# A change to a kernel

A Trainium2 kernel in Tile. Each change is traced through the code before it is run; then its result is given, and at the end why.

## The inputs

From the reference program:

~~~python
D_MODEL = 1024
BATCH = 1
SEQ = 2048
DEPTH = 1
DEC_BATCH = 8
DEC_SEQ = 1
PAST_LEN = 8192
PAGE_SIZE = 128
HEAD_DIM = 64
ATT_HEADS = 8
KV_HEADS = 4
GROUP = ATT_HEADS // KV_HEADS
ATT_WIDTH = ATT_HEADS * HEAD_DIM
KV_WIDTH = KV_HEADS * HEAD_DIM
IDX_HEADS = 8
IDX_DIM = 32
TOPK = 256
POOL_WINDOWS = (2, 4, 8, 16)
N_POOL_GROUPS = 4
POOL_GROUP_DIM = 64
POOL_WIDTH = N_POOL_GROUPS * POOL_GROUP_DIM
POOL_STATE = 15
MEM_HEADS = 4
MEM_WIDTH = MEM_HEADS * HEAD_DIM
N_MEM = 256
MIX_WIDTH = ATT_WIDTH + POOL_WIDTH + MEM_WIDTH
D_FF = 2816
CONV_WIDTH = 3
NUM_BUCKETS = 32
MAX_DISTANCE = 2048
QB = 128
EPS = 1e-6
IN_SIZES = (ATT_WIDTH, KV_WIDTH, KV_WIDTH, IDX_HEADS * IDX_DIM, IDX_DIM, IDX_HEADS, POOL_WIDTH, MEM_WIDTH)
N_IN = sum(IN_SIZES)
kernel_name = 'hymba_dsa_pool_memory_decoder_step'
~~~

The reference program's inputs, by name, type and shape:

~~~text
x_prompt: float32 [1, 2048, 1024]
x_sample: float32 [8, 1, 1024]
mem_prompt: float32 [1, 256, 1024]
cache_k: float32 [1, 640, 128, 4, 64]
cache_v: float32 [1, 640, 128, 4, 64]
cache_idx_k: float32 [1, 640, 128, 32]
cache_mem_k: float32 [1, 8, 256, 4, 64]
cache_mem_v: float32 [1, 8, 256, 4, 64]
state_pool: float32 [1, 8, 15, 256]
state_conv: float32 [1, 8, 2, 5632]
page_table: int32 [8, 64]
rel_bias: float32 [32, 8]
norm1_g: float32 [1, 1024]
w_in: float32 [1, 1024, 1832]
q_norm_g: float32 [1, 64]
k_norm_g: float32 [1, 64]
mem_norm_g: float32 [1, 1024]
w_mem_kv: float32 [1, 1024, 512]
mq_norm_g: float32 [1, 64]
mk_norm_g: float32 [1, 64]
w_pool: float32 [1, 4, 64, 64]
pool_scale: float32 [1, 256]
w_out: float32 [1, 1024, 1024]
norm2_g: float32 [1, 1024]
w_up: float32 [1, 1024, 5632]
conv_w: float32 [1, 3, 5632]
conv_b: float32 [1, 5632]
w_down: float32 [1, 2816, 1024]
~~~

## The kernel

This version passes the check below. Parts that the changes do not touch are left out, as marked.

~~~python
import math
from contextlib import ExitStack
import numpy as np
import concourse.bass as bass
import concourse.tile as tile
from concourse import mybir
from concourse._compat import with_exitstack
F32 = mybir.dt.float32
F32R = mybir.dt.float32r
BF = mybir.dt.bfloat16
I32 = mybir.dt.int32
U32 = mybir.dt.uint32
AF = mybir.ActivationFunctionType
OP = mybir.AluOpType
AX = mybir.AxisListType
PSUM = bass.MemoryType.PSUM
DRAM = bass.MemoryType.DRAM
EPS = 1e-6
BIG = 2.0 ** 100
FMAX = float(np.finfo(np.float32).max)
TQ = 128
S = 2048
NB = S // TQ
D = 1024
KC = D // 128
NS = 8
HD = 64
FF = 2816
NF = FF // 128
TABW = 2176
MAGIC = float(0x5F3759DF)
TGT = 252.5
ITERS = 9
GROUPS = (((2, 3, 4, 5), (9, 8, 7, 6)), ((10, 11, 12), (15, 14, 13)))
COLS = [b for g in GROUPS for half in g for b in half]
def search_consts():
    from statistics import NormalDist
    nd = NormalDist()
    o = np.zeros((128, 5, len(COLS)), np.float32)
    for j, b in enumerate(COLS):
        for p in range(128):
            n = b * TQ + p + 1
            z = nd.inv_cdf(1.0 - TGT / n)
            lo, hi = z - 0.8, z + 0.8
            o[p, :, j] = z, lo, hi, n * (1.0 - nd.cdf(lo)) - TGT, n * (1.0 - nd.cdf(hi)) - TGT
    return o
def consts():
    return {"onehot": bias_onehot(), "search": search_consts()}
def bias_onehot():
    d = np.arange(2048)
    large = 16 + np.floor(np.log(np.maximum(d, 1) / 16.0) / math.log(128.0) * 16.0 + 1e-9).astype(np.int64)
    b = np.where(d < 16, d, np.minimum(large, 31))
    o = np.zeros((32, TABW), np.float32)
    o[b, 2047 - d] = 1.0
    return o
@with_exitstack
def tile_decoder(ctx, tc, I, O, C, dbg=None, upto=99):
# ... lines 58 to 61 left out
    def pool(name, bufs=1, side="left", stack=ctx, **kw):
        if "space" not in kw:
            kw["reuse_waits"] = "tile"
        return stack.enter_context(tc.tile_pool(name=name, bufs=bufs, side=side, **kw))
# ... lines 66 to 68 left out
    ident = cst.tile([128, 128], F32, name="ident")
# ... lines 70 to 72 left out
    flip = cst.tile([128, 128], F32, name="flip")
# ... lines 74 to 76 left out
    negJ = cst.tile([128, 128], BF, name="negJ")
    nc.vector.tensor_scalar(negJ, flip, -BIG, None, op0=OP.mult)
    comb = cst.tile([128, 2, 128], F32, name="comb")
# ... lines 80 to 84 left out
    lom = cst.tile([128, 1], F32, name="lom")
    his = cst.tile([128, 1], F32, name="his")
# ... lines 87 to 89 left out
    vcol = cst.tile([128, 32], F32, name="vcol")
    convc = cst.tile([128, 4, NF * 2], F32, name="convc")
    with tc.tile_pool(name="vps", bufs=1, space=PSUM) as vps, tc.tile_pool(name="vsb", bufs=1) as vsb:
        vrow = vsb.tile([128, 128], F32, name="vrow")
# ... lines 94 to 99 left out
        for nm in ("q_norm_g", "mq_norm_g"):
# ... lines 101 to 103 left out
        pv = vps.tile([128, 128], F32, name="pv")
        nc.tensor.transpose(pv, vrow, ident)
        nc.vector.tensor_copy(vcol, pv[:, 0:32])
        crow = vsb.tile([NF * 2, 4, 128], F32, name="crow")
# ... lines 108 to 110 left out
        pc = vps.tile([128, 4, NF * 2], F32, name="pc")
# ... lines 112 to 118 left out
    qg8 = cst.tile([128, 2], F32, name="qg8")
    nc.vector.tensor_scalar(qg8, vcol[:, 26:28], HD ** -0.5, None, op0=OP.mult)
    def bcast_rows(dst, src, n, p=128):
        dma(dst, bass.AP(tensor=src.tensor, offset=src.offset, ap=[[0, p], [1, n]]))
    kgb = cst.tile([128, 64], F32, name="kgb")
    bcast_rows(kgb, I["k_norm_g"], 64)
    mkgb = cst.tile([128, 64], F32, name="mkgb")
    bcast_rows(mkgb, I["mk_norm_g"], 64)
    tab_d = dram.tile([8, TABW], F32, name="tab_d")
    btab_d = dram.tile([2048, 8], F32, name="btab_d")
    qh_d = dram.tile([4, 128, S], F32, name="qh_d")
    ql_d = dram.tile([4, 128, S], F32, name="ql_d")
    mqh_d = dram.tile([2, 128, S], F32, name="mqh_d")
    mql_d = dram.tile([2, 128, S], F32, name="mql_d")
    mix_d = dram.tile([8, 128, S], F32, name="mix_d")
    x1_d = dram.tile([S + NS, D], F32, name="x1_d")
    hh_d = dram.tile([KC, 128, S + NS], F32, name="hh_d")
    hl_d = dram.tile([KC, 128, S + NS], F32, name="hl_d")
    snew_d = dram.tile([NS, 1], F32, name="snew_d")
    nflag_d = dram.tile([NS, 1], F32, name="nflag_d")
    crow_d = dram.tile([512, 132], F32, name="crow_d")
    s_iq_d = dram.tile([NS, 256], F32, name="s_iq_d")
    s_B_d = dram.tile([NS, 296], F32, name="s_B_d")
    s_mq_d = dram.tile([NS, 256], F32, name="s_mq_d")
    s_q_d = dram.tile([NS, 512], F32, name="s_q_d")
    with tc.tile_pool(name="bps", bufs=2, space=PSUM) as bps, tc.tile_pool(name="bsb", bufs=1) as bsb:
        oh = bsb.tile([32, TABW], F32, name="oh")
        dma(oh, C["onehot"])
        rb = bsb.tile([32, 8], F32, name="rb")
        dma(rb, I["rel_bias"])
        tsb = bsb.tile([8, TABW], F32, name="tsb")
        for c0 in range(0, TABW, 512):
            n = min(512, TABW - c0)
            p = bps.tile([8, 512], F32, name="ptab")
# ... lines 153 to 155 left out
        p = bps.tile([128, 16, 8], F32, name="pbt")
        for c in range(16):
            nc.tensor.matmul(p[:, c, :], oh[:, 128 * c:128 * c + 128], rb, start=True, stop=True)
        bsbt = bsb.tile([128, 16, 8], F32, name="bsbt")
        nc.vector.tensor_copy(bsbt, p)
        dma(btab_d.rearrange("(c p) h -> p c h", p=128), bsbt)
    def rsqrt(ss, p, n, scale, eng=None):
        v = eng or nc.vector
        x = small.tile([128, n], F32, name=f"rsx{n}", bufs=2)
        y = small.tile([128, n], F32, name=f"rsy{n}", bufs=2)
        a = small.tile([128, n], F32, name=f"rsa{n}", bufs=2)
# ... lines 167 to 173 left out
        return y
    def split_psum(ps, hi, lo):
        nc.scalar.activation(hi, ps, AF.Copy)
        nc.vector.tensor_tensor(lo, ps, hi.bitcast(F32), op=OP.subtract)
    def split_w(pool_, raw, hi, lo, g):
        nc.scalar.activation(hi, raw, AF.Copy, scale=g)
        nc.vector.scalar_tensor_tensor(lo, raw, g, hi.bitcast(F32), op0=OP.mult, op1=OP.subtract)
# ... lines 181 to 183 left out
    def load_x_T(b, xpool, xps, sq=None):
        p = TQ if b < NB else NS
        xt = xpool.tile([128, D], F32, name="xt")
        dma(xt[:p], xp[b * TQ:b * TQ + TQ] if b < NB else xs)
        if sq is not None:
            junk = xpool.tile([128, D], mybir.dt.uint8, name="xjunk", bufs=1)
            nc.scalar.activation(junk[:p], xt[:p], AF.Square, accum_out=sq[:p])
        xh, xl = [], []
        for half in range(2):
            xh.append(xpool.tile([128, 4, 128], F32R, name="xh", bufs=3))
            xl.append(xpool.tile([128, 4, 128], F32R, name="xl", bufs=2))
            px = xps.tile([128, 4, 128], F32, name="tp")
# ... lines 196 to 199 left out
        return p, lambda k: xh[k // 4][:, k % 4, :p], lambda k: xl[k // 4][:, k % 4, :p]
    def project(p, xh, xl, outs):
        for k in range(KC):
            for ps, wh, wl in outs:
                nc.tensor.matmul(ps, xh(k), wh(k), start=(k == 0), stop=False)
                nc.tensor.matmul(ps, xh(k), wl(k), start=False, stop=False)
            for ps, wh, wl in outs:
                nc.tensor.matmul(ps, xl(k), wh(k), start=False, stop=(k == KC - 1))
    def head_rms(ps, p, nh, rst, wp, tag):
        sq = wp.tile([128, 8 if tag in "qk" else nh, HD], F32, name="hsq", bufs=1)[:, :nh]
        nc.scalar.activation(sq[:p], ps, AF.Square, scale=rst)
        ss = small.tile([128, nh], F32, name=f"{tag}ss")
        nc.vector.tensor_reduce(ss[:p], sq[:p], axis=AX.X, op=OP.add)
        y = rsqrt(ss[:p], p, nh, 1.0 / HD)
        nc.vector.tensor_scalar(y, y, rst, None, op0=OP.mult)
        o = wp.tile([128, nh, HD], F32, name=f"{tag}n", bufs=1 if nh > 4 else 2)
        nc.vector.tensor_tensor(o[:p], ps, y[:, :, None].to_broadcast([p, nh, HD]), op=OP.mult)
        return o
    rst = cst.tile([128, NB + 1], F32, name="rst")
    keep = pool("keep")
    s_mix = keep.tile([128, 8, NS], F32, name="s_mix")
    wpool = keep.tile([128, 2, 128], F32, name="wpool")
# ... lines 222 to 225 left out
    sgain = keep.tile([NS, 2, HD], F32, name="sgain")
# ... lines 227 to 232 left out
    sc = {b: scp.tile([128, (b + 1) * TQ], F32, name=f"sc{b}") for b in COLS}
    tp_ = pool("tp_", side="right", stack=scst)
    srch = tp_.tile([128, 5, nb], F32, name="srch")
    dma(srch, C["search"])
    ssum = tp_.tile([128, 2, nb], F32, name="ssum")
    nc.vector.memset(ssum, 0.0)
    ssq = tp_.tile([128, nb], F32, name="ssq")
    junkA = tp_.tile([128, S], mybir.dt.uint8, name="junkA")
    junkD = tp_.tile([128, S], mybir.dt.uint8, name="junkD")
    with ExitStack() as st:
# ... lines 243 to 245 left out
        NA = 552
        HA = NA // 2
        wAh = ap_.tile([128, KC, NA], F32R, name="wAh")
        wAl = ap_.tile([128, KC, NA], F32R, name="wAl")
        for k in range(KC):
            for c in range(0, NA, HA):
                raw = ap2.tile([128, HA], F32, name="wraw")
                dma(raw, w_in[k * 128:k * 128 + 128, 1024 + c:1024 + c + HA])
                split_w(ap2, raw, wAh[:, k, c:c + HA], wAl[:, k, c:c + HA], g1(k))
        wrec = ap_.tile([128, 2, 16], F32, name="wrec")
        nc.gpsimd.iota(wrec, pattern=[[0, 2], [1, 16]], base=1, channel_multiplier=0,
                       allow_small_or_imprecise_dtypes=True)
        wlast = ap_.tile([128, 2, 1], F32, name="wlast")
# ... lines 259 to 263 left out
        ikst = ap_.tile([128, S], F32R, name="ikst")
        uT = None
        def windows(u, n, name):
            w = 15 + n
            a = ap_.tile([128, 2, w], F32, name=name + "a")
            c = ap_.tile([128, 2, w], F32, name=name + "b")
            G = nc.gpsimd.tensor_tensor
            G(a[:, :, 1:w], u[:, :, 1:w], u[:, :, 0:w - 1], op=OP.add)
            G(c[:, :, 3:w], a[:, :, 3:w], a[:, :, 1:w - 2], op=OP.add)
            nc.gpsimd.tensor_copy(a[64:128, 0, 15:w], c[64:128, 0, 15:w])
            G(a[:, 1, 7:w], c[:, 1, 7:w], c[:, 1, 3:w - 4], op=OP.add)
            G(c[:, 1, 15:w], a[:, 1, 15:w], a[:, 1, 7:w - 8], op=OP.add)
            nc.gpsimd.tensor_copy(a[64:128, 1, 15:w], c[64:128, 1, 15:w])
            return a[:, :, 15:w]
        def pool_map(u, n, first, name, put):
            s = windows(u, n, name)
            z = ap_.tile([128, 2, n], F32, name=name + "z")
# ... lines 281 to 286 left out
            for c in range(2):
                pp = aps.tile([128, 512], F32, name="pj")
                nc.tensor.matmul(pp[:, :n], wpool[:, c, :], z[:, c, :], start=True, stop=True)
                put(c, pp[:, :n])
        for b in range(NB + 1):
            sq = small.tile([128, 1], F32, name="xsq")
# ... lines 293 to 296 left out
            pA = aps.tile([128, HA], F32, name="pj")
            pB = aps.tile([128, HA], F32, name="pj")
            project(p, xh, xl, [(pA[:p], lambda k: wAh[:, k, 0:HA], lambda k: wAl[:, k, 0:HA]),
                                (pB[:p], lambda k: wAh[:, k, HA:], lambda k: wAl[:, k, HA:])])
            z = ap2.tile([128, NA], F32, name="zA")
# ... lines 302 to 312 left out
            pt = aps.tile([128, 2, 128], F32, name="tp")
            for j in range(2):
                nc.tensor.transpose(pt[:, j, :], z[:, 296 + 128 * j:424 + 128 * j], ident)
            if b % 2 == 0:
                old, uT = uT, ap2.tile([128, 2, 15 + 256], F32, name="uT")
# ... lines 318 to 323 left out
            if b % 2 == 1:
                t0 = q0 - 128
                def put(c, ps):
                    o = ap2.tile([128, 256], F32, name="po")
                    nc.scalar.activation(o, ps, AF.Copy, scale=psc(c))
                    dma(mix_d[4 + c, :, t0:t0 + 256], o)
                pool_map(uT, 256, b == 1, "pw", put)
            ikd = ap2.tile([128, 4, 32], F32, name="ikd")
            nc.gpsimd.tensor_copy(ikd, z[:, None, 256:288].to_broadcast([128, 4, 32]))
            pt = aps.tile([128, 2, 128], F32, name="tp")
# ... lines 334 to 339 left out
            iws = small.tile([128, 8], F32, name="iws")
            nc.vector.tensor_scalar(iws, z[:, 288:296], 8 ** -0.5, None, op0=OP.mult)
            iqst = []
            for half in range(2):
                iqd = ap2.tile([128, 4, 4, 32], F32, name="iqd")
                src = z[:, 128 * half:128 * half + 128].rearrange("p (h o d) -> p h o d", o=1, d=32)
                nc.gpsimd.tensor_copy(iqd, src.to_broadcast([128, 4, 4, 32]))
                pt = aps.tile([128, 4, 128], F32, name="tp")
                for j in range(4):
                    nc.tensor.transpose(pt[:, j, :], iqd[:, j], ident)
                dst = ap2.tile([128, 4, 128], F32R, name="iqst", bufs=3)
# ... lines 351 to 353 left out
            N = (b + 1) * TQ
            ng = (N + 1023) // 1024
            G = N // ng
# ... lines 357 to 359 left out
            for h in range(8):
                for g in range(ng):
                    ps = aps.tile([128, 1024], F32, name="isc")
# ... lines 363 to 366 left out
                    rl = ap2.tile([128, 1024], F32, name="rl", bufs=3)
# ... lines 368 to 386 left out
    with ExitStack() as st:
# ... lines 388 to 390 left out
        wBh = bp.tile([128, KC, 1280], F32R, name="wBh")
        wBl = bp.tile([128, KC, 1280], F32R, name="wBl")
        for k in range(KC):
            for c in range(0, 1280, 256):
                raw = bp2.tile([128, 256], F32, name="wraw")
# ... lines 396 to 398 left out
        for b in range(NB + 1):
            p, xh, xl = load_x_T(b, bp2, bps)
            rs = rst[:p, b:b + 1]
            z = bp2.tile([128, 20, HD], F32, name="zB")
            zf = z.rearrange("p h d -> p (h d)")
            pq = [bps.tile([128, 512], F32, name="pj", bufs=3) for _ in range(3)]
# ... lines 405 to 410 left out
            ss = small.tile([128, 16], F32, name="hss")
            for i in range(2):
                sq = bp2.tile([128, 8, HD], F32, name="hsq", bufs=1)
# ... lines 414 to 430 left out
            pt = bps.tile([128, 4, 128], F32, name="tp")
            for j in range(4):
                nc.tensor.matmul(pt[:, j, :], zf[:, 128 * j:128 * j + 128], flip, start=True, stop=True)
            qh = bp2.tile([128, 4, 128], F32R, name="qh", bufs=1)
            ql = bp2.tile([128, 4, 128], F32R, name="ql", bufs=1)
# ... lines 436 to 439 left out
            pt = bps.tile([128, 2, 128], F32, name="tp")
            for j in range(2):
                nc.tensor.transpose(pt[:, j, :], zf[:, 768 + 128 * j:896 + 128 * j], ident)
            mqh = bp2.tile([128, 2, 128], F32R, name="mqh", bufs=1)
            mql = bp2.tile([128, 2, 128], F32R, name="mql", bufs=1)
# ... lines 445 to 452 left out
    kst = kvp.tile([128, 4, S], F32R, name="kst")
    nsel = [kvp.tile([128, (b + 1) * TQ], BF, name=f"nsel{b}") for b in range(NB)]
    tps = pool("tps", side="right", stack=scst, space=PSUM)
    tq = pool("tq", bufs=2, side="right", stack=scst)
    V = nc.vector
# ... lines 458 to 461 left out
    ones = tp_.tile([128, 1], F32, name="ones")
    V.memset(ones, 1.0)
    i8 = tp_.tile([128, 8], F32, name="i8")
    nc.gpsimd.iota(i8, pattern=[[1, 8]], base=1, channel_multiplier=0, allow_small_or_imprecise_dtypes=True)
    def choose(gi):
        cd, ca = GROUPS[gi]
        blocks = list(cd) + list(ca)
        n, nd = len(blocks), len(cd)
        j0 = COLS.index(blocks[0])
        sl = slice(j0, j0 + n)
        T = lambda nm, dt=F32, k=None: tp_.tile([128, n] if k is None else [128, k, n], dt, name=f"{nm}{gi}")
        rn, hn = T("rn"), T("hn")
        for i, b in enumerate(blocks):
            V.memset(rn[:, i:i + 1], 1.0 / ((b + 1) * TQ))
            V.memset(hn[:, i:i + 1], (b + 1) * TQ / 2.0 - TGT)
        mean, var, sd, a = T("mean"), T("var"), T("sd"), T("a")
        V.tensor_tensor(mean, ssum[:, 0, sl], ssum[:, 1, sl], op=OP.add)
        V.tensor_tensor(mean, mean, rn, op=OP.mult)
        V.tensor_tensor(var, ssq[:, sl], rn, op=OP.mult)
        V.tensor_tensor(a, mean, mean, op=OP.mult)
        V.tensor_tensor(var, var, a, op=OP.subtract)
        V.tensor_scalar(var, var, 1e-20, None, op0=OP.max)
        V.tensor_scalar(sd.bitcast(I32), var.bitcast(I32), -0.5, MAGIC, op0=OP.mult, op1=OP.add)
        for _ in range(2):
            V.tensor_tensor(a, var, sd, op=OP.mult)
            V.scalar_tensor_tensor(a, a, -0.5, sd, op0=OP.mult, op1=OP.mult)
            V.scalar_tensor_tensor(sd, a, 1.5, sd, op0=OP.add, op1=OP.mult)
        V.tensor_tensor(sd, sd, var, op=OP.mult)
        cur, lo, hi, df = T("cur", k=2), T("lo", k=2), T("hi", k=2), T("df", k=2)
        for t, z in ((cur, 0), (lo, 1), (hi, 2)):
            V.tensor_tensor(t[:, 0], srch[:, z, sl], sd, op=OP.mult)
            V.tensor_tensor(t[:, 0], t[:, 0], mean, op=OP.add)
        V.tensor_copy(lo[:, 1], srch[:, 3, sl])
        V.tensor_copy(hi[:, 1], srch[:, 4, sl])
        nT, cnt, g, pg, ng_, png, nok = T("nT"), T("cnt"), T("g"), T("pg"), T("ng"), T("png"), T("nok")
        V.memset(pg, 0.0)
        V.memset(png, 0.0)
        th, r = cur[:, 0], cur[:, 1]
        for it in range(ITERS):
            V.tensor_scalar(nT[:, nd:], th[:, nd:], -1.0, None, op0=OP.mult)
            for i, b in enumerate(blocks):
                N = (b + 1) * TQ
# ... lines 504 to 528 left out
            V.tensor_scalar(nok, nok, 3.6 ** 2, None, op0=OP.is_gt)
            V.copy_predicated(th, nok.bitcast(I32), a)
            g, pg, ng_, png = pg, g, png, ng_
        V.tensor_scalar(r, r, -1.0, 256.0 - TGT, op0=OP.mult, op1=OP.add)
        keep8 = tp_.tile([128, n, 8], F32, name=f"keep{gi}")
        V.tensor_tensor(keep8, r[:, :, None].to_broadcast([128, n, 8]), i8[:, None, :].to_broadcast([128, n, 8]), op=OP.is_ge)
        V.tensor_scalar(keep8, keep8, 2.0, -1.0, op0=OP.mult, op1=OP.add)
        V.tensor_scalar(keep8, keep8, FMAX, None, op0=OP.mult)
        for i, b in enumerate(blocks):
            N = (b + 1) * TQ
            tm = tq.tile([128, S], F32, name="tm")[:, :N]
            V.tensor_scalar(tm, sc[b], th[:, i:i + 1], -FMAX, op0=OP.is_ge, op1=OP.mult)
            nc.gpsimd.tensor_tensor(tm, tm, sc[b], op=OP.add)
            m8 = tp_.tile([128, 8], F32, name="m8", bufs=2)
# ... lines 543 to 547 left out
        V.tensor_tensor(a, cnt, nT, op=OP.not_equal)
        bad = tp_.tile([128, 1], F32, name=f"bad{gi}")
        V.tensor_reduce(bad, a, axis=AX.X, op=OP.max)
        pf = tps.tile([1, 1], F32, name="pf")
        nc.tensor.matmul(pf, bad, ones, start=True, stop=True)
        fi = tp_.tile([1, 1], I32, name=f"fi{gi}")
        V.tensor_copy(fi, pf)
        rv = nc.values_load(fi[0:1, 0:1], engines=[mybir.EngineType.DVE], min_val=0, max_val=128)
        kp, pb, msk, cand = T("kp", I32), T("pb", I32), T("msk", I32), T("cand", I32)
        with tc.If(rv > 0):
            def count(thr, op):
                for i, b in enumerate(blocks):
                    V.tensor_scalar(junkD[:, :(b + 1) * TQ], sc[b], thr(i), 0.0, op0=op, op1=OP.add,
                                    accum_out=cnt[:, i:i + 1])
# ... lines 562 to 574 left out
            for i, b in enumerate(blocks):
                N = (b + 1) * TQ
                v = thr[:, i:i + 1]
                for c in range(0, N, 1024):
                    w = min(1024, N - c)
                    x = sc[b][:, c:c + w]
                    eq = tq.tile([128, S], F32, name="tm")
                    rk = tq.tile([128, S], F32, name="tm")
                    V.tensor_scalar(eq[:, :w], x, v, None, op0=OP.is_equal)
                    V.tensor_tensor_scan(rk[:, :w], ones.to_broadcast([128, w]), eq[:, :w],
                                         g[:, i:i + 1] if c else 0.0, op0=OP.mult, op1=OP.add)
                    V.tensor_copy(g[:, i:i + 1], rk[:, w - 1:w])
                    V.scalar_tensor_tensor(eq[:, :w], rk[:, :w], cnt[:, i:i + 1], eq[:, :w], op0=OP.is_lt, op1=OP.mult)
                    V.scalar_tensor_tensor(nsel[b][:, c:c + w], x, v, eq[:, :w], op0=OP.is_le, op1=OP.subtract)
    for gi in range(len(GROUPS)):
        choose(gi)
    with ExitStack() as st:
        kp2 = pool("kp2", bufs=2, stack=st)
        kps = pool("kps", bufs=2, stack=st, space=PSUM)
        for b in range(0, NB, 2):
            kr = kp2.tile([128, 2, 256], F32, name="kr")
            dma(kr, k_p[0, 0, b * TQ:b * TQ + 256].rearrange("(c p) h d -> p c (h d)", p=128))
            pt = kps.tile([128, 2, 2, 128], F32, name="ktp")
# ... lines 598 to 605 left out
    if "nsel" in dbg:
        with tc.tile_pool(name="dbgp", bufs=1) as dp:
            for b in range(NB):
                t = dp.tile([128, S], F32, name="dbgt")
# ... lines 610 to 617 left out
    mkst = mkp.tile([128, 4, 256], F32R, name="mkst")
    mvst = mkp.tile([128, 2, 4, 128], F32R, name="mvst")
    with ExitStack() as st:
        mp = pool("mp", bufs=1, stack=st)
        mps = pool("mps", bufs=2, stack=st, space=PSUM)
        mw = mp.tile([128, KC, 512], F32, name="mw")
# ... lines 624 to 626 left out
        for m in range(2):
            xt = mp.tile([128, D], F32, name="mxt")
            dma(xt, I["mem_prompt"][0, m * 128:m * 128 + 128])
            sq = small.tile([128, 1], F32, name="msq")
            junk = mp.tile([128, D], BF, name="mjunk")
            nc.scalar.activation(junk, xt, AF.Square, accum_out=sq)
            mr = rsqrt(sq, 128, 1, 1.0 / D)
            xT = mp.tile([128, KC, 128], F32, name="mxT")
            for half in range(2):
                px = mps.tile([128, 4, 128], F32, name="mtp")
# ... lines 637 to 640 left out
            pk = mps.tile([128, 512], F32, name="mpk")
# ... lines 642 to 646 left out
            mv = mp.tile([128, 4, HD], F32, name="mv", bufs=2)
# ... lines 648 to 651 left out
            pt = mps.tile([128, 2, 128], F32, name="mtp")
# ... lines 653 to 658 left out
    with ExitStack() as st:
        mp = pool("mp2", bufs=2, stack=st)
        mps = pool("mps2", bufs=1, stack=st, space=PSUM)
        for b2 in range(NB // 2):
            q0 = b2 * 256
            qa = mp.tile([128, 4, 256], F32R, name="mqa", bufs=1)
            qb = mp.tile([128, 4, 256], F32R, name="mqb", bufs=1)
# ... lines 666 to 671 left out
            for i in range(2):
                s4 = mps.tile([128, 4, 256], F32, name="ms4")
# ... lines 674 to 676 left out
                mx = small.tile([128, 4], F32, name="mmx")
                nc.vector.tensor_reduce(mx, s4, axis=AX.X, op=OP.max)
                nc.vector.tensor_scalar(mx, mx, -1.0, None, op0=OP.mult)
                e = mp.tile([128, 4, 256], F32, name="me")
                sm = small.tile([128, 4], F32, name="msm")
# ... lines 682 to 687 left out
            for h in range(4):
                pt = mps.tile([128, 2, 256], F32, name="mpt", bufs=2)
# ... lines 690 to 692 left out
                ph = mp.tile([128, 2, 256], F32R, name="mph")
                pl = mp.tile([128, 2, 256], F32R, name="mpl")
                split_psum(pt, ph, pl)
                px = mps.tile([128, 256], F32, name="mpx")
# ... lines 697 to 699 left out
                x = mp.tile([128, 256], F32, name="mx")
                nc.scalar.activation(x, px, AF.Copy)
                xs_.append(x)
                if h % 2:
                    po = mps.tile([128, 256], F32, name="mpo")
                    for j in range(2):
                        nc.tensor.matmul(po, comb[:, j, :], xs_[h - 1 + j], start=(j == 0), stop=(j == 1))
                    o = mp.tile([128, 256], F32, name="mo")
# ... lines 708 to 712 left out
    vst = vpp.tile([128, NB, 4, 128], F32R, name="vst")
    with tc.tile_pool(name="vrp", bufs=2) as vrp:
        for q in range(4):
            vr = vrp.tile([128, 4, 4, HD], F32, name="vr")
# ... lines 717 to 720 left out
    with ExitStack() as st:
# ... lines 722 to 724 left out
        for g in range(4):
            R = []
            for j in range(2):
                r = rp.tile([128, S], F32, name="R")
# ... lines 729 to 731 left out
            for b in range(NB):
                q0 = b * TQ
                if b % 2 == 0:
                    qa = wp.tile([128, 2, 256], F32R, name="qa")
                    qb = wp.tile([128, 2, 256], F32R, name="qb")
# ... lines 737 to 741 left out
                N = (b + 1) * TQ
                ng = (N + 1023) // 1024
                G = N // ng
# ... lines 745 to 747 left out
                for j in range(2):
                    t = wp.tile([128, S], F32, name="t", bufs=4)
                    mx = small.tile([128, 2], F32, name="amx")
                    sm = small.tile([128, 1], F32, name="asm")
                    for i in range(ng):
                        ps = wps.tile([128, 1024], F32, name="as")
# ... lines 754 to 772 left out
                px = wps.tile([128, 256], F32, name="ax", bufs=1)
                for k in range(0, b + 1, 2):
                    kk = min(2, b + 1 - k)
                    pt = wps.tile([128, 2, 256], F32, name="apt")
# ... lines 777 to 779 left out
                    ph = wp.tile([128, 2, 256], F32R, name="ph", bufs=3)
                    pl = wp.tile([128, 2, 256], F32R, name="pl", bufs=3)
# ... lines 782 to 785 left out
                x = wp.tile([128, 2, 128], F32, name="x")
                nc.scalar.activation(x, px.rearrange("p (j t) -> p j t", j=2)[:, :, ::-1], AF.Copy)
                po = wps.tile([128, 128], F32, name="apo", bufs=1)
                for j in range(2):
                    nc.tensor.matmul(po, comb[:, j, :], x[:, j, :], start=(j == 0), stop=(j == 1))
                o = wp.tile([128, 128], F32, name="ao")
# ... lines 792 to 799 left out
    with ExitStack() as st:
# ... lines 801 to 804 left out
        V = nc.vector
        pti = sp.tile([128, 4], I32, name="pti")
        pt_ = I["page_table"]
        dma(pti, bass.AP(tensor=pt_.tensor, offset=pt_.offset, ap=[[1, 128], [128, 4]]))
        ptf = sp.tile([128, 4], F32, name="ptf")
        V.tensor_copy(ptf, pti)
        gidx = sp.tile([128, 4, 4], I32, name="gidx")
        for q in range(4):
            V.tensor_scalar(gidx[:, :, q], ptf, 4.0, float(q), op0=OP.mult, op1=OP.add)
        iqr = sp.tile([64, 32], F32, name="iqr")
        dma(iqr, s_iq_d.rearrange("b (h d) -> (b h) d", d=32))
        iqd = sp.tile([64, 4, 32], F32, name="siqd")
        V.tensor_copy(iqd, iqr[:, None, :].to_broadcast([64, 4, 32]))
        pz = sps.tile([128, 512], F32, name="sa")
        nc.tensor.transpose(pz[:, 0:64], iqd, ident[:64, :64])
        Z = sp.tile([128, 4, 128], F32, name="Z")
# ... lines 821 to 825 left out
        wB = sp.tile([128, 4, 8], F32, name="wB")
# ... lines 827 to 831 left out
        sS = sp.tile([128, 4, 129], F32, name="sS")
        V.memset(sS[:, :, 128:129], -FMAX)
        iq8 = sp.tile([NS, 8, 32], F32, name="iq8")
        dma(iq8, s_iq_d.rearrange("b (h d) -> b h d", d=32))
        B8 = sp.tile([NS, 296], F32, name="B8")
        dma(B8, s_B_d)
        V.tensor_tensor(iq8, iq8, B8[:, None, 0:32].to_broadcast([NS, 8, 32]), op=OP.mult)
        sn = sp.tile([NS, 8], F32, name="sn")
        V.tensor_reduce(sn, iq8, axis=AX.X, op=OP.add)
        V.tensor_scalar(sn, sn, 32 ** -0.5, 0.0, op0=OP.mult, op1=OP.max)
        V.scalar_tensor_tensor(sn, sn, 8 ** -0.5, B8[:, 32:40], op0=OP.mult, op1=OP.mult)
        sn1 = sp.tile([NS, 1], F32, name="sn1")
        V.tensor_reduce(sn1, sn, axis=AX.X, op=OP.add)
# ... lines 845 to 849 left out
        for c in range(4):
            for q in range(4):
                G = sp2.tile([128, 1024], F32, name="G", bufs=3)
                nc.gpsimd.indirect_dma_start(out=G, out_offset=None, in_=ckv,
                                             in_offset=bass.IndirectOffsetOnAxis(ap=gidx[:, c, q:q + 1].bitcast(U32), axis=0))
                for u in range(2):
                    pt = sps.tile([128, 4, 128], F32, name="sa")
                    for i in range(4):
                        nc.tensor.transpose(pt[:, i, :], G[:, u * 512 + i * 128:u * 512 + i * 128 + 128], ident)
                    Tg = sp2.tile([128, 4, 128], F32, name="Tg")
                    V.tensor_copy(Tg, pt)
                    pss = sps.tile([128, 4, 128], F32, name="sb")
                    for i in range(4):
                        nc.tensor.matmul(pss[:, i, :], Tg[:, i, :], Z[:, c, :], start=True, stop=True)
                    rl = sp2.tile([128, 4, 32], F32, name="srl")
# ... lines 865 to 870 left out
        bones = sp.tile([128, 128], F32, name="bones")
# ... lines 872 to 874 left out
        tri = sp.tile([128, 128], F32, name="tri")
        nc.gpsimd.affine_select(tri, bones, pattern=[[1, 128]], compare_op=OP.is_gt, fill=0.0, base=0,
                                channel_multiplier=-1)
        ge = sp.tile([128, 4, 129], F32, name="ge")
        cn = sp.tile([128, 4], F32, name="scn")
        kp, pb, msk, cand = (sp.tile([128, 4], I32, name=n) for n in ("skp", "spb", "smsk", "scand"))
        def total(thr, op):
            V.tensor_tensor(ge, sS, thr[:, :, None].to_broadcast([128, 4, 129]), op=op)
            V.tensor_reduce(cn, ge, axis=AX.X, op=OP.add)
            p = sps.tile([128, 512], F32, name="sb")
            nc.tensor.matmul(p[:, 0:4], bones, cn, start=True, stop=True)
            return p[:, 0:4]
        V.memset(cand, 0)
        V.tensor_scalar(kp, total(cand.bitcast(F32), OP.is_ge), 255.5, None, op0=OP.is_lt)
        V.tensor_scalar(pb, kp, 31, None, op0=OP.logical_shift_left)
        V.tensor_scalar(msk, pb, 31, 0x7FFFFFFF, op0=OP.arith_shift_right, op1=OP.bitwise_and)
# ... lines 891 to 894 left out
        V.tensor_tensor(cand, pb, msk, op=OP.bitwise_xor)
        thr = cand.bitcast(F32)
        m = sp.tile([128, 4], F32, name="sm")
        V.tensor_scalar(m, total(thr, OP.is_gt), -1.0, 256.5, op0=OP.mult, op1=OP.add)
        eq = sp.tile([128, 4, 129], F32, name="seq")
        V.tensor_tensor(eq, sS, thr[:, :, None].to_broadcast([128, 4, 129]), op=OP.is_equal)
        cs = sp.tile([128, 4, 132], F32, name="scs")
        on = sp.tile([128, 1], F32, name="son")
        V.memset(on, 1.0)
        def prefix(src):
            for c in range(4):
                V.tensor_tensor_scan(cs[:, c, 0:129], on.to_broadcast([128, 129]), src[:, c, :], 0.0, op0=OP.mult, op1=OP.add)
            V.tensor_copy(cn, cs[:, :, 128])
            p = sps.tile([128, 512], F32, name="sb")
            nc.tensor.matmul(p[:, 0:4], tri, cn, start=True, stop=True)
            return p[:, 0:4]
        V.tensor_tensor(m, m, prefix(eq), op=OP.subtract)
        for c in range(4):
            V.scalar_tensor_tensor(eq[:, c, :], cs[:, c, 0:129], m[:, c:c + 1], eq[:, c, :], op0=OP.is_lt, op1=OP.mult)
        V.tensor_tensor(ge, ge, eq, op=OP.add)
        off = sp.tile([128, 4], F32, name="soff")
# ... lines 916 to 921 left out
        po = sps.tile([128, 4, 128], F32, name="sa")
        for c in range(4):
            nc.tensor.matmul(po[:, c, :], off[:, c:c + 1].to_broadcast([128, 128]), ident, start=True, stop=True)
        slot = sp.tile([128, 2], F32, name="slot")
        nc.gpsimd.iota(slot, pattern=[[128, 2]], base=0, channel_multiplier=1, allow_small_or_imprecise_dtypes=True)
        page = sp.tile([128, 2, NS], F32, name="page")
        rk = sp.tile([128, 2, NS], F32, name="srk")
        pov = po.rearrange("p c (e g) -> p (c e) g", e=2)
        le = sp.tile([128, NS, 64], F32, name="sle")
# ... lines 931 to 937 left out
        ib = sp.tile([128, NS], F32, name="ib")
        nc.gpsimd.iota(ib, pattern=[[64, NS]], base=0, channel_multiplier=0, allow_small_or_imprecise_dtypes=True)
        ci_ = sp.tile([128, 2, NS], I32, name="ci_")
        V.tensor_tensor(ci_, page, ib[:, None, :].to_broadcast([128, 2, NS]), op=OP.add)
        keyf = sp.tile([128, 2, NS], F32, name="keyf")
        phys = sp.tile([128, 2, NS], F32, name="phys")
        for u in range(2):
            for b in range(NS):
                cr = sp2.tile([128, 132], F32, name="cr", bufs=4)
# ... lines 947 to 951 left out
        isnew = sp.tile([128, 2, NS], F32, name="isnew")
        V.tensor_scalar(isnew, keyf, 127.5, -BIG, op0=OP.is_gt, op1=OP.mult)
        fi = sp.tile([128, 2, NS], F32, name="fi")
        V.tensor_scalar(fi, keyf, 127.0, None, op0=OP.min)
        row = sp.tile([128, 2, NS], I32, name="row")
        V.scalar_tensor_tensor(row, phys, 128.0, fi, op0=OP.mult, op1=OP.add)
        bi = sp.tile([128, 2, NS], I32, name="bi")
        V.scalar_tensor_tensor(fi, page, 128.0, keyf, op0=OP.mult, op1=OP.add)
        V.tensor_scalar(fi, fi, float(past - 2047), 0.0, op0=OP.subtract, op1=OP.max)
        V.tensor_scalar(bi, fi, 2047.0, None, op0=OP.min)
        kf = I["cache_k"][0].rearrange("n k h d -> (n k) (h d)")
        vf = I["cache_v"][0].rearrange("n k h d -> (n k) (h d)")
        L = sp.tile([128, 2, NS, 8], F32, name="L")
        Lb = sp.tile([128, 2, NS, 8], F32, name="Lb")
        Vg = sp.tile([128, NS, 2, 256], F32, name="Vg")
        for b in range(NS):
            qb = sp2.tile([128, 4, 2, HD], F32, name="sqb")
            src = s_q_d[b:b + 1, :]
            dma(qb.rearrange("p a j d -> p (a j d)"), bass.AP(tensor=src.tensor, offset=src.offset, ap=[[0, 128], [1, 512]]))
            for u in range(2):
                ix = lambda t: bass.IndirectOffsetOnAxis(ap=t[:, u, b:b + 1].bitcast(U32), axis=0)
                Kg = sp2.tile([128, 4, HD], F32, name="Kg")
# ... lines 974 to 976 left out
                for j in range(2):
                    pr = sp2.tile([128, 4, HD], F32, name="spr")
                    V.tensor_tensor(pr, Kg, qb[:, :, j, :], op=OP.mult)
                    V.tensor_reduce(L[:, u, b, j::2], pr, axis=AX.X, op=OP.add)
        V.tensor_tensor(L, L, Lb, op=OP.add)
        V.tensor_tensor(L, L, isnew[:, :, :, None].to_broadcast([128, 2, NS, 8]), op=OP.add)
        q64 = sp.tile([64, HD], F32, name="q64")
        dma(q64, s_q_d.rearrange("b (h d) -> (b h) d", d=HD))
        k64 = sp.tile([64, HD], F32, name="k64")
        dma(k64, bass.AP(tensor=k_s.tensor, offset=k_s.offset, ap=[[HD, 32], [0, 2], [1, HD]]))
        nf = sp.tile([64, 1], F32, name="nf")
        dma(nf, bass.AP(tensor=nflag_d.tensor, offset=nflag_d[:, :].offset, ap=[[1, NS], [0, 8], [1, 1]]))
        nbias = sp.tile([64, 1], F32, name="nbias")
        src = btab_d[2047:2048, :]
        dma(nbias, bass.AP(tensor=src.tensor, offset=src.offset, ap=[[0, NS], [1, 8], [1, 1]]))
        V.tensor_tensor(q64, q64, k64, op=OP.mult)
        ln = sp.tile([64, 1], F32, name="ln")
        V.tensor_reduce(ln, q64, axis=AX.X, op=OP.add)
        V.tensor_tensor(ln, ln, nbias, op=OP.add)
        V.tensor_scalar(nf, nf, 1.0, BIG, op0=OP.subtract, op1=OP.mult)
        V.tensor_tensor(ln, ln, nf, op=OP.add)
        def soft(Lt, n, w, nh):
            mx = sp.tile([n, 1], F32, name="smx")
            V.tensor_reduce(mx, Lt, axis=AX.X, op=OP.max)
            V.tensor_scalar(mx, mx, -1.0, None, op0=OP.mult)
            su = sp.tile([n, 1], F32, name="ssu")
            nc.scalar.activation(Lt, Lt, AF.Exp, bias=mx, accum_out=su)
            V.reciprocal(su, su)
            V.tensor_scalar(Lt, Lt, su, None, op0=OP.mult)
        def to_rows(L_, nh, name, w):
            n = NS * nh
            p = sps.tile([128, 512], F32, name="sa")
            for u in range(2):
                nc.tensor.transpose(p[:n, u * 128:u * 128 + 128], L_[:, u].rearrange("p b h -> p (b h)"), ident)
            Lt = sp.tile([n, w], F32, name=name)
            V.tensor_copy(Lt[:, 0:256], p[:n, 0:256])
            return Lt
        def to_slots(Lt, nh, name):
            n = NS * nh
            p = sps.tile([128, 512], F32, name="sa")
            for u in range(2):
                nc.tensor.transpose(p[:, u * n:u * n + n], Lt[:, u * 128:u * 128 + 128], ident[:n, :n])
            P = sp.tile([128, 2, NS, nh], F32, name=name)
            V.tensor_copy(P.rearrange("p u b h -> p (u b h)"), p[:, 0:2 * n])
            return P
# ... lines 1022 to 1024 left out
        PT = to_slots(Lt, 8, "PT")
        pr = sps.tile([128, 512], F32, name="sb")
        nc.tensor.transpose(pr[:1, 0:64], Lt[:, 256:257], ident[:64, :64])
        prow = sp.tile([1, 64], F32, name="prow")
        V.tensor_copy(prow, pr[:1, 0:64])
        vrow_ = sp.tile([1, NS * 256], F32, name="vnew")
        dma(vrow_, v_s.rearrange("l b t h d -> l (b t h d)"))
        pO = sps.tile([64, NS, 4, 2], F32, name="so", bufs=1)
# ... lines 1033 to 1042 left out
        L4 = sp.tile([128, 2, NS, 4], F32, name="L4")
        Vm = sp.tile([128, NS, 2, 256], F32, name="Vg")
        for b in range(NS):
            qb = sp2.tile([128, 4, HD], F32, name="smqb")
            src = s_mq_d[b:b + 1, :]
            dma(qb.rearrange("p a d -> p (a d)"), bass.AP(tensor=src.tensor, offset=src.offset, ap=[[0, 128], [1, 256]]))
            Km = sp2.tile([128, 2, 4, HD], F32, name="Km")
# ... lines 1050 to 1056 left out
        PM = to_slots(Lm, 4, "PM")
        pM = sps.tile([64, NS, 4], F32, name="so", bufs=1)
# ... lines 1059 to 1065 left out
        sr = sp.tile([120, 256], F32, name="sr")
        dma(sr, I["state_pool"][0].rearrange("b t c -> (b t) c"))
        ue = sp.tile([128, 2, NS, 16], F32, name="ue")
        pu = sps.tile([128, 512], F32, name="sa")
# ... lines 1070 to 1074 left out
        z = sp.tile([128, 2, NS], F32, name="sz")
# ... lines 1076 to 1079 left out
        pz = sps.tile([128, 512], F32, name="sb")
# ... lines 1081 to 1085 left out
    with ExitStack() as st:
# ... lines 1087 to 1089 left out
        woh = op_.tile([128, KC, D], F32R, name="woh")
        wol = op_.tile([128, KC, D], F32R, name="wol")
        for k in range(KC):
            raw = ow.tile([128, D], F32, name="oraw")
            dma(raw, I["w_out"][0, k * 128:k * 128 + 128])
            split_psum(raw, woh[:, k, :], wol[:, k, :])
        for b in range(NB + 1):
            p = TQ if b < NB else NS
            q0 = b * TQ
            if b < NB:
                mt = ow.tile([128, KC, 128], F32, name="mt")
# ... lines 1101 to 1103 left out
            mh = ow.tile([128, KC, 128], F32R, name="mh")
            ml = ow.tile([128, KC, 128], F32R, name="ml")
            split_psum(mt, mh[:, :, :p], ml[:, :, :p])
            xt = ow.tile([128, D], F32, name="oxt")
            dma(xt[:p], xp[q0:q0 + TQ] if b < NB else xs)
            py = ops.tile([128, D], F32, name="opy")
# ... lines 1110 to 1117 left out
            x1 = ow.tile([128, D], F32, name="x1")
            nc.vector.tensor_tensor(x1[:p], py[:p], xt[:p], op=OP.add)
            dma(x1_d[q0:q0 + p], x1[:p])
            sq = small.tile([128, 1], F32, name="osq")
            hn = ow.tile([128, D], F32, name="hn")
# ... lines 1123 to 1125 left out
            hh = ow.tile([128, KC, 128], F32R, name="hh")
            hl = ow.tile([128, KC, 128], F32R, name="hl")
            for half in range(2):
                ph = ops.tile([128, 4, 128], F32, name="oph")
# ... lines 1130 to 1140 left out
    NG = 2
    with ExitStack() as st:
        fp = pool("fp", stack=st)
        cw = lambda j, c: convc[:, j, c:c + 1]
        scb = fp.tile([128, NS, 2 * NF], F32, name="scb")
        with tc.tile_pool(name="sv", bufs=1) as sv, tc.tile_pool(name="svps", bufs=2, space=PSUM) as svps:
            scv = sv.tile([128, NS, 2, 2 * NF], F32, name="scv")
# ... lines 1148 to 1150 left out
            for r0 in range(0, nrow, 128):
                n = min(128, nrow - r0)
                srow = sv.tile([128, 128], F32, name="srow", bufs=2)
                dma(srow[:n], flat[r0:r0 + n])
                pt = svps.tile([128, 128], F32, name="svt")
                nc.tensor.transpose(pt[:, :n], srow[:n], ident[:n, :n])
                nc.vector.tensor_copy(svf[:, r0:r0 + n], pt[:, :n])
            sct = sv.tile([128, NS, 2 * NF], F32, name="sct")
# ... lines 1159 to 1167 left out
        ups = fp.tile([128, NS, 2 * NF], F32, name="ups")
        upp = fp.tile([128, 2, 2 * NF], F32, name="upp")
        bounds = [0, 768, 1408, 2048]
        for ci in range(3):
# ... lines 1172 to 1175 left out
            C = 2 + n + ns
            n0 = (C // 2 + 1) // 2 * 2
            o = 512 - n0
            hh = fp.tile([128, KC, 776], F32R, name="fhh")
            hl = fp.tile([128, KC, 776], F32R, name="fhl")
# ... lines 1181 to 1188 left out
            for r0, p in blocks:
                y = fp.tile([128, D], F32, name="yacc", bufs=7)
# ... lines 1191 to 1193 left out
            for f in range(NF):
                wr = f2.tile([128, KC, 2, 128], F32, name="wr")
# ... lines 1196 to 1198 left out
                uh = f2.tile([128, KC, 2, 128], F32R, name="uh")
                ul = f2.tile([128, KC, 2, 128], F32R, name="ul")
                for k in range(KC):
                    split_w(f2, wr[:, k], uh[:, k], ul[:, k], g2(k))
                dr = f2.tile([128, D], F32, name="dr")
                dma(dr, I["w_down"][0, f * 128:f * 128 + 128])
                dh = f3.tile([128, D], F32R, name="dh")
                dl = f3.tile([128, D], F32R, name="dl")
                split_psum(dr, dh, dl)
                ct = []
                for j in range(2):
                    fc = j * NF + f
                    pu = fps.tile([128, 1024], F32, name="upg" if j == 0 else "upv")
# ... lines 1212 to 1217 left out
                    c_ = f2.tile([128, 768], F32, name=f"ct{j}")
# ... lines 1219 to 1233 left out
                ah = f3.tile([128, 768], F32R, name="ah")
                al = f3.tile([128, 768], F32R, name="al")
                split_psum(ct[0][:, :m], ah[:, :m], al[:, :m])
                acts.append((ah, al, dh, dl))
                if len(acts) == NG or f == NF - 1:
                    for (r0, p), y in zip(blocks, yacc):
                        py = fps.tile([128, D], F32, name="py", bufs=2)
# ... lines 1241 to 1256 left out
        pt = fps.tile([128, 1024], F32, name="upg")
        nc.tensor.transpose(pt[:4 * NF, 0:128], upp, ident)
        o = fp.tile([128, 128], F32, name="cpo")
        nc.vector.tensor_copy(o[:4 * NF], pt[:4 * NF, 0:128])
        dma(conv_p[0, 0].rearrange("j (f c) -> (j f) c", c=128), o[:4 * NF])
        for q in range(4):
            pt = fps.tile([128, 1024], F32, name="upg")
            nc.tensor.transpose(pt[:4 * NF, 0:128], ups[:, 2 * q:2 * q + 2, :], ident)
            o = fp.tile([128, 128], F32, name="cpo")
# ... lines 1266 to 1268 left out
_INS = ["x_prompt", "x_sample", "mem_prompt", "cache_k", "cache_v", "cache_idx_k", "cache_mem_k", "cache_mem_v",
# ... lines 1270 to 1272 left out
_OUTS = [(1, 2048, 1024), (8, 1, 1024), (1, 1, 2048, 4, 64), (1, 1, 2048, 4, 64), (1, 1, 2048, 32), (1, 1, 15, 256),
         (1, 1, 2, 5632), (1, 1, 256, 4, 64), (1, 1, 256, 4, 64), (1, 8, 1, 4, 64), (1, 8, 1, 4, 64), (1, 8, 1, 32),
         (1, 8, 15, 256), (1, 8, 2, 5632)]
def kernel(**inputs):
# ... lines 1277 to 1280 left out
    for name in _INS:
        a = np.ascontiguousarray(inputs[name])
        arrays[f"in_{name}_dram"] = a
        ins[name] = nc.dram_tensor(f"in_{name}_dram", a.shape, mybir.dt.from_np(a.dtype), kind="ExternalInput").ap()
    cs = {}
    for name, a in consts().items():
        arrays[f"in_{name}_dram"] = a
        cs[name] = nc.dram_tensor(f"in_{name}_dram", a.shape, F32, kind="ExternalInput").ap()
    outs = [nc.dram_tensor(f"out_{i}_dram", s, F32, kind="ExternalOutput").ap() for i, s in enumerate(_OUTS)]
    with tile.TileContext(nc) as tc:
        tile_decoder(tc, ins, outs, cs)
    r = run_bass_kernel_spmd(nc, [arrays], core_ids=[0])
    return tuple(r.results[0][f"out_{i}_dram"] for i in range(len(_OUTS)))
~~~

## The check

Each version is built for the chip and then run in the instruction-level simulator with its race detector on. The run must end, and the outputs must be finite and agree with the reference within bounds. A version can fail by a data race, a semaphore race, a deadlock, NaN or inf, wrong values, a read of memory that it has not written, or a refusal by the build. The simulator fills memory that was never written with NaN and refuses most reads of bytes that still belong to an earlier tile. Tile gives a tile its slot at its first write; tiles of one tag take their slots in the order in which the code first writes them, while other ready work may be reordered; a deadlock over slots is found when the kernel is built.

## Change 1, to the kernel above

~~~diff
--- before.py
+++ after.py
@@ -31,8 +31,9 @@
 MAGIC = float(0x5F3759DF)
 TGT = 252.5
 ITERS = 9
-GROUPS = (((2, 3, 4, 5), (9, 8, 7, 6)), ((10, 11, 12), (15, 14, 13)))
-COLS = [b for g in GROUPS for half in g for b in half]
+BY_V, BY_S = (2, 3, 4, 5, 6, 7, 9, 10, 11, 12), (8, 13, 14, 15)
+COLS = BY_V + BY_S
+CTX = {"schedule_with_timeline_sim": True}
 def search_consts():
     from statistics import NormalDist
     nd = NormalDist()
@@ -463,21 +464,18 @@
     V.memset(ones, 1.0)
     i8 = tp_.tile([128, 8], F32, name="i8")
     nc.gpsimd.iota(i8, pattern=[[1, 8]], base=1, channel_multiplier=0, allow_small_or_imprecise_dtypes=True)
-    def choose(gi):
-        cd, ca = GROUPS[gi]
-        blocks = list(cd) + list(ca)
-        n, nd = len(blocks), len(cd)
-        j0 = COLS.index(blocks[0])
-        sl = slice(j0, j0 + n)
-        T = lambda nm, dt=F32, k=None: tp_.tile([128, n] if k is None else [128, k, n], dt, name=f"{nm}{gi}")
+    def choose():
+        blocks = COLS
+        n, nd = len(blocks), len(BY_V)
+        T = lambda nm, dt=F32, k=None: tp_.tile([128, n] if k is None else [128, k, n], dt, name="{nm}")
         rn, hn = T("rn"), T("hn")
         for i, b in enumerate(blocks):
             V.memset(rn[:, i:i + 1], 1.0 / ((b + 1) * TQ))
             V.memset(hn[:, i:i + 1], (b + 1) * TQ / 2.0 - TGT)
         mean, var, sd, a = T("mean"), T("var"), T("sd"), T("a")
-        V.tensor_tensor(mean, ssum[:, 0, sl], ssum[:, 1, sl], op=OP.add)
+        V.tensor_tensor(mean, ssum[:, 0], ssum[:, 1], op=OP.add)
         V.tensor_tensor(mean, mean, rn, op=OP.mult)
-        V.tensor_tensor(var, ssq[:, sl], rn, op=OP.mult)
+        V.tensor_tensor(var, ssq[:], rn, op=OP.mult)
         V.tensor_tensor(a, mean, mean, op=OP.mult)
         V.tensor_tensor(var, var, a, op=OP.subtract)
         V.tensor_scalar(var, var, 1e-20, None, op0=OP.max)
@@ -487,12 +485,12 @@
             V.scalar_tensor_tensor(a, a, -0.5, sd, op0=OP.mult, op1=OP.mult)
             V.scalar_tensor_tensor(sd, a, 1.5, sd, op0=OP.add, op1=OP.mult)
         V.tensor_tensor(sd, sd, var, op=OP.mult)
-        cur, lo, hi, df = T("cur", k=2), T("lo", k=2), T("hi", k=2), T("df", k=2)
+        cur, lo, hi, df = T("cur", k=2), T("lo", k=2), T("hi", k=2), T("d", k=2)
         for t, z in ((cur, 0), (lo, 1), (hi, 2)):
-            V.tensor_tensor(t[:, 0], srch[:, z, sl], sd, op=OP.mult)
+            V.tensor_tensor(t[:, 0], srch[:, z], sd, op=OP.mult)
             V.tensor_tensor(t[:, 0], t[:, 0], mean, op=OP.add)
-        V.tensor_copy(lo[:, 1], srch[:, 3, sl])
-        V.tensor_copy(hi[:, 1], srch[:, 4, sl])
+        V.tensor_copy(lo[:, 1], srch[:, 3])
+        V.tensor_copy(hi[:, 1], srch[:, 4])
         nT, cnt, g, pg, ng_, png, nok = T("nT"), T("cnt"), T("g"), T("pg"), T("ng"), T("png"), T("nok")
         V.memset(pg, 0.0)
         V.memset(png, 0.0)
@@ -530,7 +528,7 @@
             V.copy_predicated(th, nok.bitcast(I32), a)
             g, pg, ng_, png = pg, g, png, ng_
         V.tensor_scalar(r, r, -1.0, 256.0 - TGT, op0=OP.mult, op1=OP.add)
-        keep8 = tp_.tile([128, n, 8], F32, name=f"keep{gi}")
+        keep8 = tp_.tile([128, n, 8], F32, name="keep")
         V.tensor_tensor(keep8, r[:, :, None].to_broadcast([128, n, 8]), i8[:, None, :].to_broadcast([128, n, 8]), op=OP.is_ge)
         V.tensor_scalar(keep8, keep8, 2.0, -1.0, op0=OP.mult, op1=OP.add)
         V.tensor_scalar(keep8, keep8, FMAX, None, op0=OP.mult)
@@ -546,11 +544,11 @@
             V.tensor_scalar(nsel[b], tm, -0.75 * FMAX, 0.0, op0=OP.is_gt, op1=OP.add, accum_out=cnt[:, i:i + 1])
             V.memset(nT[:, i:i + 1], (b + 1) * TQ - 256.0)
         V.tensor_tensor(a, cnt, nT, op=OP.not_equal)
-        bad = tp_.tile([128, 1], F32, name=f"bad{gi}")
+        bad = tp_.tile([128, 1], F32, name="bad")
         V.tensor_reduce(bad, a, axis=AX.X, op=OP.max)
-        pf = tps.tile([1, 1], F32, name="pf")
+        pf = tps.tile([1, 1], F32, name="p")
         nc.tensor.matmul(pf, bad, ones, start=True, stop=True)
-        fi = tp_.tile([1, 1], I32, name=f"fi{gi}")
+        fi = tp_.tile([1, 1], I32, name="fi")
         V.tensor_copy(fi, pf)
         rv = nc.values_load(fi[0:1, 0:1], engines=[mybir.EngineType.DVE], min_val=0, max_val=128)
         kp, pb, msk, cand = T("kp", I32), T("pb", I32), T("msk", I32), T("cand", I32)
@@ -586,8 +584,7 @@
                     V.tensor_copy(g[:, i:i + 1], rk[:, w - 1:w])
                     V.scalar_tensor_tensor(eq[:, :w], rk[:, :w], cnt[:, i:i + 1], eq[:, :w], op0=OP.is_lt, op1=OP.mult)
                     V.scalar_tensor_tensor(nsel[b][:, c:c + w], x, v, eq[:, :w], op0=OP.is_le, op1=OP.subtract)
-    for gi in range(len(GROUPS)):
-        choose(gi)
+    choose()
     with ExitStack() as st:
         kp2 = pool("kp2", bufs=2, stack=st)
         kps = pool("kps", bufs=2, stack=st, space=PSUM)
@@ -1287,7 +1284,7 @@
         arrays[f"in_{name}_dram"] = a
         cs[name] = nc.dram_tensor(f"in_{name}_dram", a.shape, F32, kind="ExternalInput").ap()
     outs = [nc.dram_tensor(f"out_{i}_dram", s, F32, kind="ExternalOutput").ap() for i, s in enumerate(_OUTS)]
-    with tile.TileContext(nc) as tc:
+    with tile.TileContext(nc, **CTX) as tc:
         tile_decoder(tc, ins, outs, cs)
     r = run_bass_kernel_spmd(nc, [arrays], core_ids=[0])
     return tuple(r.results[0][f"out_{i}_dram"] for i in range(len(_OUTS)))
~~~

### Trace

1. Inventory, in diff order.
- Constants: `GROUPS` gives way to `BY_V` (10 blocks) and `BY_S` (4); `COLS = BY_V + BY_S`; `CTX` is new.
- `choose(gi)` becomes `choose()`: `blocks = COLS`, `nd = len(BY_V)`, `sl` goes, and the name in `T` becomes `name="{nm}"`.
- `ssum`, `ssq` and `srch` are read over all columns instead of `[..., sl]`.
- `T("df")` becomes `T("d")`.
- Names `keep{gi}`, `bad{gi}`, `pf` and `fi{gi}` become `"keep"`, `"bad"`, `"p"` and `"fi"`.
- Two calls to `choose` become one.
- `TileContext(nc, **CTX)`.

2. Columns. The old `COLS` was 2,3,4,5,9,8,7,6,10,11,12,15,14,13, which is 14 entries. The new one is 2,3,4,5,6,7,9,10,11,12 followed by 8,13,14,15, again 14 and the same set. Does any per-column table go stale? `search_consts` enumerates `COLS` itself, and `sc = {b: ... for b in COLS}` is keyed by block. `T` shapes follow `n = len(blocks)` = 14. The lines that fill `ssum` and `ssq` lie in the omitted 368–386, so which column index they use is not shown. `COLS` is a list built from two tuples: `BY_V + BY_S` is a tuple, which supports iteration and `len`. Both uses printed here iterate only. No printed line is hurt.

3. Full-width reads. `ssum[:, 0]` is `[128, nb]`, `mean` is `[128, 14]`. `srch` is `[128, 5, nb]` and receives `C["search"]` of width `len(COLS)` = 14, so `nb` must be 14 for that DMA. `srch[:, z]` is then `[128, 14]`, equal to `t[:, 0]` from `T("cur", k=2)` of shape `[128, 2, 14]`. Shapes agree. All are fp32 in SBUF starting at partition 0, so the quadrant rule for two SBUF inputs of VectorE is not touched.

4. Split at `nd`. `V.tensor_scalar(nT[:, nd:], th[:, nd:], -1.0, ...)` now covers columns 10..13, four of them. Blocks in columns 0..9 are the VectorE half and 10..13 the other. Lines 504–528, which branch on the half, are left out, so nothing more can be said about them.

5. Tags. What does the `name` argument decide? The kernel itself answers. `Vm = sp.tile([128, NS, 2, 256], F32, name="Vg")` reuses the storage of `Vg` under one name, and `eq` and `rk` are both taken as `name="tm"` from the `bufs=2` pool `tq`. Tiles with one name in one pool therefore share that tag's slots. The old lambda used `name=f"{nm}{gi}"`, so `rn0`, `hn0`, `mean0` and the rest had a tag each.

6. The new lambda writes `name="{nm}"` with no `f` before the quote. Is the braces text substituted anywhere? It is a plain Python string literal; nothing calls `.format` on it. So every `T(...)` call yields the name `{nm}`: `rn, hn, mean, var, sd, a, cur, lo, hi, d, nT, cnt, g, pg, ng, png, nok, kp, pb, msk, cand`, 21 printed calls, one tag. The pattern fits a mechanical removal of `f"`: `"df"` turned into `"d"` and `"pf"` into `"p"` in the same diff.

7. Slot count of that tag. `tp_ = pool("tp_", side="right", stack=scst)` passes no `bufs`, and `pool` defaults to `bufs=1`. `T` passes no `bufs` either, unlike `m8` with `bufs=2`. The tag `{nm}` has one slot, sized for the largest, 2 × 14 × 4 = 112 bytes of payload. Space is no problem.

8. First trips by hand. `V.memset(rn[:, 0:1], ...)` is the first write of `rn` and takes the only slot. `V.memset(hn[:, 0:1], ...)` is the first write of `hn`; it needs the slot, so it waits for the release of `rn`. The release of `rn` depends on all its accessors: 14 memsets, then `V.tensor_tensor(mean, mean, rn, op=OP.mult)` and `V.tensor_tensor(var, ssq[:], rn, op=OP.mult)`.

9. Can those two readers go ahead? Both write tiles of the same tag. `mean` is first written by `V.tensor_tensor(mean, ssum[:, 0], ssum[:, 1], op=OP.add)`, after `hn` in tag order, and `var` later still. So `hn` waits for `rn`, `rn` waits for the multiply into `mean`, and `mean` waits for the slot held by `rn`. Could reordering of other ready work help? The remaining 13 `rn` memsets can be placed, but no ready instruction frees the slot. Even putting `mean` before `hn` would not help: `V.tensor_tensor(mean, mean, rn, ...)` needs `rn` and `mean` live together. The cycle holds on every schedule.

10. Remaining names, briefly. `keep`, `bad` and `fi` are each taken once now that `choose` runs once; no other printed tile in `tp_` carries those names. `p` in `tps` is likewise single, and it is one PSUM bank at most. `m8` is unchanged. Does an expression still use `gi`, `sl`, `cd` or `ca`? None of the printed lines of `choose` does; the omitted ones are not shown.

11. `CTX` passes `schedule_with_timeline_sim=True`. The Trainium skill does not say what that option does, and it adds no slot. It may change the order of placement, which step 9 shows is immaterial.

12. Weighing. Columns, shapes and the single call close on the printed lines. The one-slot tag `{nm}` holding tiles that must live together is certain, and it is met at build time before any data moves. The forecast is a slot deadlock reported while scheduling, at the first write of `hn`.

Verdict before the run: it deadlocks (chance of passing: 2 in 100).

### Result

The version deadlocked.

~~~text
DeadlockException: Deadlock detected!
Tile {nm}_6295 (needed by I-6297, InstMemset from kernel.py::474) is waiting for a slot of tag '{nm}' (without tag= or offset=, a tile's tag is its name) of pool 'tp_' (bufs=1); all of that tag's slots are held by {nm}_6294.
If the tiles on a line above must be live at the same time, raise bufs= for their tag or give some of them another tag.
  line 1287, in kernel: with tile.TileContext(nc, **CTX) as tc:
~~~

## Trying a fix

Steps 6 to 9 found it. `{nm}_6294` is `rn`, holding the only slot (bufs=1); `{nm}_6295` is `hn`, whose first memset is I-6297 at kernel.py::474. The `T` lambda set this off. The repair is to give each `T` tile its own tag, which restoring the `f` does.

~~~diff
--- before.py
+++ after.py
@@ -468,5 +468,5 @@
         blocks = COLS
         n, nd = len(blocks), len(BY_V)
-        T = lambda nm, dt=F32, k=None: tp_.tile([128, n] if k is None else [128, k, n], dt, name="{nm}")
+        T = lambda nm, dt=F32, k=None: tp_.tile([128, n] if k is None else [128, k, n], dt, name=f"{nm}")
         rn, hn = T("rn"), T("hn")
         for i, b in enumerate(blocks):
~~~

The 21 printed calls yield 21 different tags, none shared with another printed tile of `tp_`, so `rn`, `hn` and `mean` can live together. Padded to 32 bytes, a 14-column tile takes 64, as 8 plus 6 columns did in two tags, so space does not grow. The left-out search lines, the 10 to 4 split and the scheduler option remain untested and could hide another fault; a pass is still much likelier. Chance of passing: 87 in 100.

The patched version passed the check.

The pass confirms that the missing `f` was the fault and that nothing else in the change fails the check. It does not show what the left-out search lines do, and the patched version was not run on a chip. The patch cures the fault: each `T` tile has its own tag again. It adds no order and gives up no part of the change; one `choose()`, the new columns and `CTX` stay.

## Why change 1 failed

The rule comes from the message: without `tag=` or `offset=`, a tile's tag is its name. Tiles of one tag share its `bufs` slots, so tiles that must be live together need as many slots or different tags. In the kernel before the change, `name=f"{nm}{gi}"` protected these lines by giving each `T` tile its own tag in the `bufs=1` pool `tp_`.

On a chip. The build stops while the instructions are being ordered, so no program exists and nothing reaches a chip.

The trace in hindsight. The forecast was right, and by the true cause. Steps 6 to 9 decided it. The count of 21 calls, the 112 bytes and the four columns 10..13 recount correctly.

Step 2 is false in "`COLS` is a list built from two tuples": it is a tuple. Its "Both uses printed here iterate only" is false too: `len(COLS)` in `search_consts` and `blocks = COLS` are also printed. Neither affects the finding.

Step 4's assignment of columns 0..9 to VectorE rests on a name and left-out lines. Step 11's "it adds no slot" was a guess about the option; for this tag the message, with `bufs=1` under `CTX`, bears it out. The patched version passes with `CTX` and the new `COLS` in place, so neither fails the check, although the left-out lines remain unread.

To carry over. When a change rewrites tile names, work out the string that each one evaluates to, since without `tag=` or `offset=` it is the tag. Tiles may share a tag, but if more of them must be live at once than the tag has slots, the build deadlocks.
